# Dilated-branch scores: far-group matmuls widened to one pass each, with their second half folded into the distance table on the Vector engine

A Trainium2 kernel in raw Bass, reviewed for correctness before it was run.

## The reference

~~~python
import jax, jax.numpy as jnp
from jax import lax
import numpy as np
D_MODEL = 1024
BATCH = 1
SEQ = 512
DEPTH = 1
HEAD_DIM = 64
A_Q_HEADS = 8
A_KV_HEADS = 2
A_GROUP = A_Q_HEADS // A_KV_HEADS
B_GROUPS = ((128, 1), (512, 4), (2048, 16))
B_HEADS_PER_GROUP = 4
B_HEADS = B_HEADS_PER_GROUP * len(B_GROUPS)
GRID_W = 64
ROPE_THETA = 10000.0
Q_BLOCK = 128
N_EXPERTS = 16
EXPERT_FF = 1024
EC_CAPACITY_FACTOR = 2
NORM_EPS = 1e-6
NEG_INF = -1e30
A_Q_W = A_Q_HEADS * HEAD_DIM
A_KV_W = A_KV_HEADS * HEAD_DIM
B_W = B_HEADS * HEAD_DIM
B_OUT_W = B_HEADS_PER_GROUP * HEAD_DIM
N_IN = A_Q_W + 2 * A_KV_W + 3 * B_W + 2 * D_MODEL
kernel_name = "hybrid_gqa2drope_dilated_alibi_ecmoe"
def rms_norm(x, g):
    xf = x.astype(jnp.float32)
    y = xf * lax.rsqrt(jnp.mean(xf * xf, axis=-1, keepdims=True) + NORM_EPS)
    return (y * g.astype(jnp.float32)).astype(x.dtype)
def axial_rope_tables(seq):
    rows = seq // GRID_W
    row_id = jnp.repeat(jnp.arange(rows, dtype=jnp.float32), GRID_W)
    col_id = jnp.tile(jnp.arange(GRID_W, dtype=jnp.float32), rows)
    half = HEAD_DIM // 2
    inv_freq = 1.0 / (ROPE_THETA ** (jnp.arange(0, half, 2, dtype=jnp.float32) / half))
    ang_r = row_id[:, None] * inv_freq[None, :]
    ang_c = col_id[:, None] * inv_freq[None, :]
    return (jnp.cos(ang_r)[:, None, :], jnp.sin(ang_r)[:, None, :],
            jnp.cos(ang_c)[:, None, :], jnp.sin(ang_c)[:, None, :])
def _rotate(x, cos, sin):
    n = x.shape[-1] // 2
    x1, x2 = x[..., :n], x[..., n:]
    return jnp.concatenate([x1 * cos - x2 * sin, x2 * cos + x1 * sin], axis=-1)
def apply_axial_rope(x, tables):
    cos_r, sin_r, cos_c, sin_c = tables
    xf = x.astype(jnp.float32)
    half = HEAD_DIM // 2
    out = jnp.concatenate([_rotate(xf[..., :half], cos_r, sin_r),
                           _rotate(xf[..., half:], cos_c, sin_c)], axis=-1)
    return out.astype(x.dtype)
def axial_gqa_attention(q, k, v, q_g, k_g):
    bsz, seq, _ = q.shape
    q = rms_norm(q.reshape(bsz, seq, A_Q_HEADS, HEAD_DIM), q_g)
    k = rms_norm(k.reshape(bsz, seq, A_KV_HEADS, HEAD_DIM), k_g)
    v = v.reshape(bsz, seq, A_KV_HEADS, HEAD_DIM)
    tables = axial_rope_tables(seq)
    q = apply_axial_rope(q, tables) * (HEAD_DIM ** -0.5)
    k = apply_axial_rope(k, tables)
    q = q.reshape(bsz, seq, A_KV_HEADS, A_GROUP, HEAD_DIM)
    def block(s0):
        qb = lax.dynamic_slice_in_dim(q, s0, Q_BLOCK, axis=1)
        s = jnp.einsum('bqkgd,bskd->bkgqs', qb, k).astype(jnp.float32)
        p = jax.nn.softmax(s, axis=-1).astype(v.dtype)
        return jnp.einsum('bkgqs,bskd->bqkgd', p, v)
    starts = jnp.arange(seq // Q_BLOCK, dtype=jnp.int32) * Q_BLOCK
    o = lax.map(block, starts)
    return jnp.moveaxis(o, 0, 1).reshape(bsz, seq, A_Q_W)
def dilated_window_attention(q, k, v):
    bsz, seq, _ = q.shape
    n_g = len(B_GROUPS)
    q = q.reshape(bsz, seq, n_g, B_HEADS_PER_GROUP, HEAD_DIM) * (HEAD_DIM ** -0.5)
    k = k.reshape(bsz, seq, n_g, B_HEADS_PER_GROUP, HEAD_DIM)
    v = v.reshape(bsz, seq, n_g, B_HEADS_PER_GROUP, HEAD_DIM)
    qs = [q[:, :, gi] for gi in range(n_g)]
    ks = [k[:, :, gi] for gi in range(n_g)]
    vs = [v[:, :, gi] for gi in range(n_g)]
    slopes = jnp.exp2(-8.0 * jnp.arange(1, B_HEADS + 1, dtype=jnp.float32) / B_HEADS)
    slopes = slopes.reshape(n_g, B_HEADS_PER_GROUP)
    def block(s0):
        t = s0 + jnp.arange(Q_BLOCK, dtype=jnp.int32)
        outs, lses = [], []
        for gi, (window, dil) in enumerate(B_GROUPS):
            n_side = window // (2 * dil)
            off = np.arange(-n_side, n_side + 1, dtype=np.int32) * dil
            idx = t[:, None] + jnp.asarray(off)[None, :]
            valid = (idx >= 0) & (idx < seq)
            idxc = jnp.clip(idx, 0, seq - 1)
            qb = lax.dynamic_slice_in_dim(qs[gi], s0, Q_BLOCK, axis=1)
            kg = ks[gi][:, idxc]
            vg = vs[gi][:, idxc]
            s = jnp.einsum('bqhd,bqkhd->bhqk', qb, kg).astype(jnp.float32)
            s = s - slopes[gi][:, None, None] * jnp.abs(jnp.asarray(off, jnp.float32))[None, None, :]
            s = jnp.where(valid[None, None], s, NEG_INF)
            lse = jax.nn.logsumexp(s, axis=-1)
            p = jnp.exp(s - lse[..., None]).astype(vg.dtype)
            outs.append(jnp.einsum('bhqk,bqkhd->bqhd', p, vg))
            lses.append(lse)
        w = jax.nn.softmax(jnp.stack(lses, axis=0), axis=0)
        w = jnp.swapaxes(w, 2, 3)[..., None]
        o = jnp.sum(jnp.stack(outs, axis=0).astype(jnp.float32) * w, axis=0)
        return o.astype(v.dtype)
    starts = jnp.arange(seq // Q_BLOCK, dtype=jnp.int32) * Q_BLOCK
    o = lax.map(block, starts)
    return jnp.moveaxis(o, 0, 1).reshape(bsz, seq, B_OUT_W)
def expert_choice_swiglu(h, w_router, w_gate, w_up, w_down):
    bsz, seq, dm = h.shape
    cap = EC_CAPACITY_FACTOR * seq // N_EXPERTS
    aff = jax.nn.softmax(jnp.einsum('bsd,de->bse', h, w_router).astype(jnp.float32), axis=-1)
    g, idx = lax.top_k(jnp.swapaxes(aff, 1, 2), cap)
    xin = jax.vmap(lambda hb, ib: hb[ib])(h, idx)
    a = jnp.einsum('becd,edf->becf', xin, w_gate)
    u = jnp.einsum('becd,edf->becf', xin, w_up)
    y = jnp.einsum('becf,efd->becd', jax.nn.silu(a) * u, w_down) * g[..., None].astype(h.dtype)
    return jax.vmap(lambda ib, yb: jnp.zeros((seq, dm), yb.dtype).at[ib.reshape(-1)].add(yb.reshape(-1, dm)))(idx, y)
def setup_inputs(seed: int = 0) -> dict:
    key = jax.random.key(seed)
    ks = jax.random.split(key, 16)
    f32 = jnp.float32
    nrm = lambda k, shape, fan_in: jax.random.normal(k, shape, f32) * (fan_in ** -0.5)
    gain = lambda k, shape: 1.0 + 0.02 * jax.random.normal(k, shape, f32)
    return {
        "x": jax.random.normal(ks[0], (BATCH, SEQ, D_MODEL), f32),
        "norm1_g": gain(ks[1], (DEPTH, D_MODEL)),
        "w_in": nrm(ks[2], (DEPTH, D_MODEL, N_IN), D_MODEL),
        "b_gates": 0.1 * jax.random.normal(ks[3], (DEPTH, 2 * D_MODEL), f32),
        "q_norm_g": gain(ks[4], (DEPTH, HEAD_DIM)),
        "k_norm_g": gain(ks[5], (DEPTH, HEAD_DIM)),
        "w_o_a": nrm(ks[6], (DEPTH, A_Q_W, D_MODEL), A_Q_W),
        "w_o_b": nrm(ks[7], (DEPTH, B_OUT_W, D_MODEL), B_OUT_W),
        "w_out": nrm(ks[8], (DEPTH, D_MODEL, D_MODEL), D_MODEL),
        "norm2_g": gain(ks[9], (DEPTH, D_MODEL)),
        "w_router": nrm(ks[10], (DEPTH, D_MODEL, N_EXPERTS), D_MODEL),
        "w_gate": nrm(ks[11], (DEPTH, N_EXPERTS, D_MODEL, EXPERT_FF), D_MODEL),
        "w_up": nrm(ks[12], (DEPTH, N_EXPERTS, D_MODEL, EXPERT_FF), D_MODEL),
        "w_down": nrm(ks[13], (DEPTH, N_EXPERTS, EXPERT_FF, D_MODEL), EXPERT_FF),
        "normf_g": gain(ks[14], (D_MODEL,)),
    }
def reference(x, norm1_g, w_in, b_gates, q_norm_g, k_norm_g, w_o_a, w_o_b, w_out,
              norm2_g, w_router, w_gate, w_up, w_down, normf_g):
    splits = np.cumsum([A_Q_W, A_KV_W, A_KV_W, B_W, B_W, B_W, D_MODEL])
    for l in range(DEPTH):
        h = rms_norm(x, norm1_g[l])
        z = jnp.einsum('bsd,dn->bsn', h, w_in[l])
        qa, ka, va, qb, kb, vb, ga, gb = jnp.split(z, splits, axis=-1)
        gate_a = jax.nn.sigmoid(ga + b_gates[l, :D_MODEL])
        gate_b = jax.nn.sigmoid(gb + b_gates[l, D_MODEL:])
        ya = jnp.einsum('bsc,cd->bsd', axial_gqa_attention(qa, ka, va, q_norm_g[l], k_norm_g[l]), w_o_a[l])
        yb = jnp.einsum('bsc,cd->bsd', dilated_window_attention(qb, kb, vb), w_o_b[l])
        x = x + jnp.einsum('bsc,cd->bsd', gate_a * ya + gate_b * yb, w_out[l])
        x = x + expert_choice_swiglu(rms_norm(x, norm2_g[l]), w_router[l], w_gate[l], w_up[l], w_down[l])
    return rms_norm(x, normf_g)
_drawn_inputs = setup_inputs
def setup_inputs(seed=0):
    import zlib
    import numpy as np
    out = dict(_drawn_inputs(seed))
    spreads = {}
    factors = {'norm1_g': 7.175,
     'b_gates': 7.675,
     'q_norm_g': 8.0,
     'k_norm_g': 8.0,
     'norm2_g': 3.278,
     'normf_g': 2.876}
    for name, (base, spread) in spreads.items():
        noise = np.random.default_rng([zlib.crc32(name.encode()), seed]).standard_normal(out[name].shape)
        drawn = base * np.exp(spread * noise) if base else spread * noise
        out[name] = __import__('jax').numpy.asarray(drawn.astype(out[name].dtype))
    for name, factor in factors.items():
        out[name] = (out[name] * factor).astype(out[name].dtype)
    return out
~~~

## The kernel before

This version passed the check below.

Parts that the change does not touch are left out, as marked.

~~~python
import math
from contextlib import ExitStack
import numpy as np
import concourse.bass as bass
from concourse import mybir
ALU = mybir.AluOpType
ACT = mybir.ActivationFunctionType
F32 = mybir.dt.float32
F32R = mybir.dt.float32r
I32 = mybir.dt.int32
AX = mybir.AxisListType.X
P = 128
SEQ = 512
D = 1024
NT = SEQ // P
KC = D // P
HD = 64
A_HEADS, A_KV = 8, 2
B_GROUPS = ((128, 1), (512, 4), (2048, 16))
NG = len(B_GROUPS)
B_HPG = 4
B_HEADS = NG * B_HPG
A_Q_W, A_KV_W, B_W = A_HEADS * HD, A_KV * HD, B_HEADS * HD
NE = 16
FF = 1024
CAP = 2 * SEQ // NE
EPS = 1e-6
GRID_W = 64
ROPE_THETA = 10000.0
FAR = 1e32
HUGE = 3e38
NO_ROW = 4096
KIB = 1024
COL_A = 0
COL_BQ = A_Q_W + 2 * A_KV_W
COL_BK = COL_BQ + B_W
COL_BV = COL_BK + B_W
COL_GA = COL_BV + B_W
COL_GB = COL_GA + D
RING = 4
SLOTS = 16
FIRST_PARTED, LAST_PARTED = (*range(8, 17), 19, 20), (81, *range(90, 96))
EXTRA_HOMES = 4
EXTRA = {16: 16, 7: 17, 18: 18, 19: 19, 32: 18, 33: 19}
HALF_OUT = D // P // 2
SCALE = HD ** -0.5
SLOPES = [2.0 ** (-8.0 * (i + 1) / B_HEADS) for i in range(B_HEADS)]
def strips_in_order():
    out = [("a", i) for i in range((A_Q_W + 2 * A_KV_W) // P)]
    out += [("v", i) for i in (4, 5, 0, 1, 2, 3)]
    for hp in range(B_HPG // 2):
        out += [(kind, g, hp) for kind in "qk" for g in range(NG)]
    for j in range(KC):
        out += [("ga", j), ("gb", j), ("wo", j)]
    return out + [("out", i) for i in range(D // P)]
def encoder_block(nc, x, norm1_g, w_in, b_gates, q_norm_g, k_norm_g, w_o_a, w_o_b, w_out, norm2_g,
                  w_router, w_gate, w_up, w_down, normf_g, identity, rope, distance, slots, out):
    strips = strips_in_order()
    at = {s: n for n, s in enumerate(strips)}
# ... lines 60 to 65 left out
    OA, OB = A_Q_W // P, B_HPG * HD // P
# ... lines 67 to 73 left out
    w_lo = sb("w_lo", [RING, KC, P], 64, F32R)
    first_hi = sb("first_hi", [2, KC, P], 80, F32R)
    first_lo = sb("first_lo", [2, KC, P], 88, F32R)
    first_raw = sb("first_raw", [2, KC, P], 96)
    oT_hi = sb("oT_hi", [OA + OB, SEQ], 80, F32R)
    oT_lo = sb("oT_lo", [OA + OB, SEQ], 92, F32R)
    ident = sb("ident", [P], 104)
    small = sb("small", [256], 104.5)
    rope_t = sb("rope_t", [2, 2, NT, HD], 105.5)
    W0 = 111.5
    x_in = sb("x_in", [NT, D], W0)
    g1_row = sb("g1_row", [D], W0 + 24)
    ones = sb("ones", [P], 76)
    rope_in = sb("rope_in", [2, NT, HD], W0 + 16)
    t1 = sb("t1", [A_HEADS + A_KV, HD], W0 + 16)
    t2 = sb("t2", [A_HEADS + A_KV, HD], W0 + 18.5)
    pT = sb("pT", [2, NT, SEQ], W0)
    probs_a = [sb(f"probs_a{i}", [SEQ], W0 + 16 + 2 * i) for i in range(3)]
    probs_b = [sb(f"probs_b{i}", [SEQ + 2 * P], W0 + at_) for i, at_ in enumerate((16, 19, 56))]
    vB = sb("vB", [NT, B_W], W0 + 22)
    vA = sb("vA", [NT, A_KV_W], W0 + 34)
    qA = sb("qA", [A_HEADS, SEQ], W0 + 36, F32R)
    kA = sb("kA", [A_KV, 2, SEQ], W0 + 52, F32R)
    dist = sb("dist", [NT, SEQ + 2 * P], W0 + 36)
    pT_dil = sb("pT_dil", [2, 2, SEQ], W0 + 48)
    rotated = sb("rotated", [2, A_HEADS + A_KV, HD], W0)
    squares = sb("squares", [D], W0 + 60)
    zA = sb("zA", [NT, A_HEADS + A_KV, HD], W0 + 60)
    qB = sb("qB", [NG, 2, SEQ], W0 + 60, F32R)
    kB = sb("kB", [2, NG, 2, SEQ], W0 + 72, F32R)
    qB_next = sb("qB_next", [2, SEQ], 105.5, F32R)
    stage_e = sb("stage_e", [2, SEQ], W0 + 60)
    m_a = sb("m_a", [SEQ], W0 + 48)
    m_b = sb("m_b", [SEQ], W0 + 50)
    mT = sb("mT", [NT, 2, KC, P], W0 + 64, F32R)
    x2 = sb("x2", [NT, D], 80)
    out_hi = sb("out_hi", [HALF_OUT, KC, P], W0, F32R)
    out_lo = sb("out_lo", [HALF_OUT, KC, P], W0 + 16, F32R)
    squares2 = sb("squares2", [D], 105.5)
    h2T = sb("h2T", [2, KC, P], 96)
    LANES = 32 + NE
    aff_wide = sb("aff_wide", [NT, 32], 111)
    aff = aff_wide[:, :, 0:NE]
    aff_parts = sb("aff_parts", [NT, NE // 2, 3, 2], 110.25, F32R)
    pos = sb("pos", [NT, NE], 109.75)
    slot_id = sb("slot_id", [CAP], 110)
    logit = sb("logit", [NT, NE], 110.25)
    w_rt = sb("w_rt", [KC, NE], 110.5)
    w_rt_wide = sb("w_rt_wide", [KC, 32], W0 + 28)
# ... lines 123 to 134 left out
    HALF = KC // 2
    PART = HALF // 2
    END = PART // 2
# ... lines 138 to 162 left out
    last_y = sb("last_y", [D], 48)
    row_ids = sb("row_ids", [NT, 2], 105.28125, F32R)
    row_steps = sb("row_steps", [NT], 105.3125, I32)
    row_at = sb("row_at", [1], 105.34375, I32)
    repeated = small[:, 220:221]
    ones_row = sb("ones_row", [P], 111)
    junk = sb("junk", [2, SEQ], 105.5)
    g2 = small[:, 8:16]
    g2_rows = small[:, 192:200]
    bg = small[:, 16:32]
    ssq, rstd = small[:, 32:36], small[:, 36:40]
    neg_half = small[:, 40:80]
    ssqA, rstdA = small[:, 80:120], small[:, 120:160]
    nmax, rsum, rinv = small[:, 160:164], small[:, 164:168], small[:, 168:172]
    smax, ssum, sinv = small[:, 172:176], small[:, 176:180], small[:, 180:184]
    ssq_half = small[:, 184:192]
    gq, gk = sb("gq", [HD], W0 + 70), sb("gk", [HD], W0 + 70.25)
    with ExitStack() as ctx:
        def sem(name):
            return ctx.enter_context(nc.semaphore(name))
        psum = ctx.enter_context(nc.psum_tensor("psum", [P, 8, 512], F32))
        bank = [psum[:, i, :] for i in range(8)]
        scores_two = [psum[:, 2 * i:2 * i + 2, :].rearrange("p b n -> p (b n)")[:, 0:SEQ + 2 * P]
                      for i in range(2)]
        turned_two = [psum[:, 4 + 2 * i:6 + 2 * i, :].rearrange("p b (k i) -> p (b k) i", i=P)
                      for i in range(2)]
        g1_wide = psum[:, 2:4, :].rearrange("p b n -> p (b n)")
        pp = bank[0:4]
        tp = bank[4:8]
        ident_in = sem("ident_in")
        ones_set = sem("ones_set")
        g1_in = sem("g1_in")
        g1_spread = sem("g1_spread")
        rope_parts_in = sem("rope_parts_in")
        gains_in = sem("gains_in")
        x_tile_in = [sem(f"x_tile_in{c}") for c in range(NT)]
        dist_in = sem("dist_in")
        w_raw_in = [sem(f"w_raw_in{i}") for i in range(RING + 2)]
        w_split = sem("w_split")
        w_hi_done = sem("w_hi_done")
        neg_half_set = sem("neg_half_set")
        sumsq_done = sem("sumsq_done")
        pool_step = sem("pool_step")
        rstd_done = sem("rstd_done")
        x_normed = sem("x_normed")
        x_turned = sem("x_turned")
        hT_hi_done = sem("hT_hi_done")
        hT_lo_done = sem("hT_lo_done")
        proj_done = sem("proj_done")
        proj_read_act = sem("proj_read_act")
        proj_read_dve = sem("proj_read_dve")
        dve_step = sem("dve_step")
        first_gates_open = sem("first_gates_open")
        a_sumsq = sem("a_sumsq")
        a_rstd = sem("a_rstd")
        a_rotated = sem("a_rotated")
        a_turned = sem("a_turned")
        a_hi_done = sem("a_hi_done")
        a_lo_done = sem("a_lo_done")
        score_done = sem("score_done")
        nmax_done = sem("nmax_done")
        exp_done = sem("exp_done")
        probs_normed = sem("probs_normed")
        probs_turned = sem("probs_turned")
        pT_done = sem("pT_done")
        pv_done = sem("pv_done")
        o_hi_done = sem("o_hi_done")
        o_lo_done = sem("o_lo_done")
        col_hi_done = sem("col_hi_done")
        branch_done = sem("branch_done")
        gates_used = sem("gates_used")
        merged = sem("merged")
        silu_half = sem("silu_half")
        m_hi_done = sem("m_hi_done")
        m_lo_done = sem("m_lo_done")
        w_slot_in = [sem(f"w_slot_in{i}") for i in range(SLOTS + EXTRA_HOMES)]
        w_slot_used = [sem(f"w_slot_used{i}") for i in range(SLOTS + EXTRA_HOMES)]
        router_in = sem("router_in")
        gf_in = sem("gf_in")
        ones_row_set = sem("ones_row_set")
        gf_spread = sem("gf_spread")
        gf_done = sem("gf_done")
        sumsq2 = sem("sumsq2")
        rstd2 = sem("rstd2")
        xn_hi_done = sem("xn_hi_done")
        xn_lo_done = sem("xn_lo_done")
# ... lines 249 to 309 left out
        NA = A_HEADS * NT
        RES0 = g_at[("res", 0, 0)]
        N_COL = 2 * NG * 2
        N_TOK = 4 * NT
# ... lines 314 to 339 left out
        HALVES = [(w, h, e) for e in range(2) for h in range(2) for w in (w_gate, w_up)]
        HALVES += [(w_down, h, e) for e in range(2) for h in range(2)]
        PAIRS = NE // 2
# ... lines 343 to 352 left out
        N_PARTS = 2 * len(HALVES) * PAIRS
        tenants = [[m for m in range(N_PARTS) if place_of(m) == i] for i in range(SLOTS + EXTRA_HOMES)]
        LAST_DOWN = N_PARTS - 8
# ... lines 356 to 374 left out
        N_COL_A = 2 * NG + 1
        A_LEAD = 6
        A_FILL = [min(N_COL_A * KC, A_LEAD + 2 + (i + 1) * (N_COL_A * KC - A_LEAD - 2) // (NA - 1)) for i in range(NA)]
        O_READ, O_LOW = (10, 19, 26), (11, 21, NA)
        A_LOWS = (5, 7, 10, 16, 20, 26)
        B_HIGHS, B_LOWS = (NA + 4, NA + 6, NA + 7), (NA + 6, NA + 7, NA + 8)
        B_FILL = ([2, 3, 4, 5, 7, 8, 8, 8], [3, 6, 7, 8, 11, 14, 16, 16])
        Q_BANKS, K_BANK = (0, 1, 3, 0), 2
        A_READ = [("q", 0), ("q", 1), ("q", 2), ("k", 0), ("q", 3), ("k", 1)]
# ... lines 384 to 389 left out
        def filled_at(plan, g):
            return next(i for i, steps in enumerate(plan) if steps >= KC * (g + 1))
        def q_of(hp, hh, g):
            if hp and g == 0:
                return qB_next[:, hh, :]
# ... lines 395 to 401 left out
        BY_ACT = 3 * P
        LOW_BY_POOL = [(2, 1), (3, 0), (3, 1)]
# ... lines 404 to 407 left out
        HALVED = 2
# ... lines 409 to 550 left out
        def _(pool):
# ... lines 552 to 559 left out
            def power(sums, into, n, width, done):
                settle(pool.tensor_scalar(into, sums, 1.0 / width, EPS, ALU.mult, ALU.add))
                pool.tensor_tensor(into, into, neg_half[:, 0:n], ALU.pow).then_inc(done, 1)
            def power_of_sum(c):
                pool.wait_ge(ssq3, c + 1)
                settle(pool.tensor_scalar(rstd[:, c:c + 1], ssq[:, c:c + 1], 1.0, EPS, ALU.mult, ALU.add))
                pool.tensor_tensor(rstd[:, c:c + 1], rstd[:, c:c + 1], neg_half[:, 0:1], ALU.pow).then_inc(rstd3, 1)
            def rstd_of_x(c):
# ... lines 568 to 575 left out
            for c in range(NT):
                pool.wait_ge(sumsq2, c + 1)
                if c == NT - 1:
                    pool.wait_ge(sumsq2, NT + 1)
                    settle(pool.tensor_tensor(ssq[:, c:c + 1], ssq[:, c:c + 1], ssq_half[:, 0:1], ALU.add))
                power(ssq[:, c:c + 1], rstd[:, c:c + 1], 1, D, rstd2)
            pool.wait_ge(logits_done, NT)
# ... lines 583 to 608 left out
        def _(act_):
# ... lines 610 to 640 left out
            act_.dma_start(rope_in[:, :, :, :], rope).then_inc(rope_parts_in, 16)
            for dst, src in ((gq, q_norm_g), (gk, k_norm_g)):
                act_.dma_start(dst[:, :], src[0].partition_broadcast(P)).then_inc(rope_parts_in, 16)
            square_x(3)
            high_hT(1)
# ... lines 646 to 673 left out
            def load_gains():
                for dst, src in ((g2, norm2_g[0]), (bg, b_gates[0])):
                    act_.dma_start(dst, src.rearrange("(k p) -> p k", p=P),
                                   allow_slow_non_contiguous=True).then_inc(gains_in, 16)
                act_.dma_start(g2_rows, norm2_g[0].rearrange("(h p k) -> p h k", h=2, p=P),
                               allow_slow_non_contiguous=True).then_inc(gains_in, 16)
            def load_router():
                act_.dma_start(w_rt[:, :, :], w_router[0].rearrange("(k p) e -> p k e", p=P)).then_inc(router_in, 16)
# ... lines 682 to 707 left out
            def read_probs(u):
                head, c = divmod(u, NT)
                cols = slice(P * c, P * c + P)
                if head >= 2:
                    act_.wait_ge(pv_done, head // 2)
                act_.wait_ge(probs_turned, u + 1)
                last = act_.activation(pT[:, head % 2, :, cols],
                                       tp[(0, 3)[u % 2]][:, :].rearrange("p (k i) -> p k i", i=P), ACT.Copy)
                if u >= NA:
                    last = act_.activation(pT_dil[:, head % 2, :, cols],
                                           tp[1][:, 0:2 * P].rearrange("p (g i) -> p g i", i=P), ACT.Copy)
                last.then_inc(pT_done, 1)
            def read_o(i):
                act_.wait_ge(pv_done, i + 1)
                act_.activation(oT_hi[:, i, :], tp[2][:, :], ACT.Copy).then_inc(o_hi_done, 1)
            def high_col(g, hh):
                _, kind, grp, hp = col_groups[g]
                act_.wait_ge(proj_done, N_TOK + g + 1)
                src = bank[bank_of[N_TOK + g]]
                half = slice(HD * hh, HD * hh + HD)
                other = slice(HD - HD * hh, 2 * HD - HD * hh)
                if kind == "q":
                    last = act_.activation(q_of(hp, hh, grp)[half, :], src[half, :], ACT.Copy,
                                           scale=SCALE / SLOPES[2 * hp + hh])
                else:
                    act_.activation(kB[half, hh, grp, 0, :], src[half, :], ACT.Copy)
                    last = act_.activation(kB[other, hh, grp, 1, :], src[half, :], ACT.Copy)
                last.then_inc(col_hi_done, 1)
            for u in range(NA + 4):
                if u < NA:
                    soft_exp(u, SEQ, pp[u % 3][:, :])
                    if u == 3 * NA // 4:
                        act_.dma_start(dist[:, :, :], distance).then_inc(dist_in, 16)
                if 2 <= u < NA + 2:
                    read_probs(u - 2)
                for g in range(N_COL_A):
                    filled = filled_at(A_FILL, g)
                    if u == (filled + 2 if g < N_COL_A - 1 else NA + 1):
                        high_col(g, 0)
                    if u == (filled + 3 if g < N_COL_A - 1 else NA + 1):
                        high_col(g, 1)
                    if u == filled + 4 and g < 2 * KC // RING:
                        split_hi(at[col_groups[g][1:]] + RING)
                if u in (1, 2):
                    split_hi(13 + u)
                if u in O_READ:
                    read_o(O_READ.index(u))
            for hp in range(2):
                first, end = NA + 2 * NT * hp, NA + 2 * NT * (hp + 1)
                if hp:
                    for g in range(2 * NG + 2, 4 * NG):
                        high_col(g, 0)
                        high_col(g, 1)
                        split_hi(at[col_groups[g][1:]] + RING)
                    read_o(OA)
                for u in range(first, end + 2):
                    if u == NA + 1:
                        read_o(OA - 1)
# ... lines 766 to 934 left out
        def _(pe):
# ... lines 936 to 940 left out
            def keep_clock(n, into=tp[1]):
                for _ in range(n):
                    pe.matmul(into[:, 0:P], ident[:, :], ident[:, :], start=True, stop=True)
            def turn_x(c):
                width = KC // pieces(c)
# ... lines 946 to 1033 left out
            for _ in range(10):
                pe.matmul(bank[1][:, 0:P], ones[:, :], ones[:, :], start=True, stop=True)
            pe.wait_ge(g1_in, 16)
            for f in range(2):
                pe.matmul(bank[2 + f][:, :], ones[0:1, :], g1_row[0:1, SEQ * f:SEQ * f + SEQ],
                          start=True, stop=True).then_inc(g1_spread, 1)
            pe.wait_ge(ident_in, 16)
            keep_clock(3, bank[1])
# ... lines 1042 to 1052 left out
            turn_a(0)
            tok_group("v", 0, 2)
            turn_a(1)
            tok_group("v", 0, 3, 0, HALF)
            turn_a(2)
            tok_group("v", 0, 3, HALF, KC)
            turn_a(3)
            def scores_a(u):
                h, c = divmod(u, NT)
                for kind, i, first in (("k", 0, 0), ("q", 3, 2), ("k", 1, 2 * NT)):
                    if u == first:
                        pe.wait_ge(a_hi_done, a_read(kind, i))
                        pe.wait_ge(a_lo_done, a_read(kind, i))
                if u >= 3:
                    pe.wait_ge(exp_done, u - 2)
                for v in range(2):
                    mm = pe.matmul(pp[u % 3][:, :], qA[:, h, P * c:P * c + P],
                                   kA[:, h // (A_HEADS // A_KV), v, :], start=(v == 0), stop=(v == 1))
                mm.then_inc(score_done, 1)
            def scores_b(u):
                head, c = divmod(u - NA, NT)
                cols = slice(P * c, P * c + P)
                if u >= NA + 2:
                    pe.wait_ge(nmax_done, u - 1)
                for g in range(NG):
                    dst = scores_two[u % 2][:, 0:SEQ] if g == 0 else \
                        scores_two[u % 2][:, SEQ + P * (g - 1):SEQ + P * g]
                    for v in range(2):
                        keys = kB[:, head % 2, g, v, :] if g == 0 else kB[:, head % 2, g, v, cols]
                        mm = pe.matmul(dst, q_of(head // 2, head % 2, g)[:, cols], keys, start=(v == 0), stop=(v == 1))
                mm.then_inc(score_done, 1)
            def turn_probs(u):
                pe.wait_ge(probs_normed, u + 1)
                if u >= NA:
                    pe.wait_ge(pT_done, u)
                    for g in range(2):
                        pe.transpose(tp[1][:, P * g:P * g + P],
                                     probs_of(u)[:, SEQ + P * g:SEQ + P * g + P], ident[:, :])
                elif u >= 2:
                    pe.wait_ge(pT_done, u - 1)
                for k in range(NT):
                    t = pe.transpose(tp[(0, 3)[u % 2]][:, P * k:P * k + P],
                                     probs_of(u)[:, P * k:P * k + P], ident[:, :])
                t.then_inc(probs_turned, 1)
            def values_a(i):
                pe.wait_ge(pT_done, 2 * NT * (i + 1))
                if i:
                    pe.wait_ge(o_lo_done, i)
                kv = 2 * i // (A_HEADS // A_KV)
                for k in range(NT):
                    for hh in range(2):
                        mm = pe.matmul(tp[2][HD * hh:HD * hh + HD, :], vA[:, k, HD * kv:HD * kv + HD],
                                       pT[:, hh, k, :], start=(k == 0), stop=(k == NT - 1))
                mm.then_inc(pv_done, 1)
            def values_b(hp):
                pe.wait_ge(pT_done, NA + 2 * NT * (hp + 1))
                pe.wait_ge(o_lo_done, OA + hp)
                for k in range(NT):
                    for hh in range(2):
                        v0 = HD * (2 * hp + hh)
                        pe.matmul(tp[2][HD * hh:HD * hh + HD, :], vB[:, k, v0:v0 + HD], pT[:, hh, k, :],
                                  start=(k == 0), stop=False, skip_group_check=True)
                for g in range(1, NG):
                    for c in range(NT):
                        for hh in range(2):
                            v0 = HD * (g * B_HPG + 2 * hp + hh)
                            cols = slice(P * c, P * c + P)
                            mm = pe.matmul(tp[2][HD * hh:HD * hh + HD, cols], vB[:, c, v0:v0 + HD],
                                           pT_dil[:, hh, g - 1, cols], start=False, stop=(g == NG - 1),
                                           skip_group_check=True)
                mm.then_inc(pv_done, 1)
            cols_a = [(g, at[g[1:]]) for g in col_groups[:N_COL_A]]
# ... lines 1125 to 1135 left out
            pe.wait_ge(exp_done, NA)
            pe.wait_ge(proj_read_dve, 2 * NG)
            for hp in range(2):
                todo = [(g, at[g[1:]]) for g in col_groups[N_COL_A:N_COL_A + 1]] if hp == 0 else \
# ... lines 1140 to 1164 left out
                if hp == 0:
                    for g in col_groups[3 * NG:]:
                        col_group(g, at[g[1:]])
                    pe.wait_ge(proj_read_dve, 2 * NG + 2)
                    values_b(0)
                    pe.wait_ge(proj_read_dve, 4 * NG)
                else:
                    col_steps(("gate", 1, 0), at[("ga", 1)], KC // 2, KC)
# ... lines 1173 to 1228 left out
            def add_four(c):
                pe.wait_ge(four_parts_read, 1 + c // 2)
                pe.wait_ge(four_sum_set, 1)
                pe.matmul(bank[logit_bank[c]][:, 0:NE], four_parts[:, c % 2, :], four_sum[:, :], start=True, stop=True)\
                    .then_inc(logits_done, 1)
            def turn_aff(j):
# ... lines 1235 to 1280 left out
            pe.wait_ge(within_done, 1)
            pe.matmul(bank[1][:, 0:2 * NE], later[:, :], within[:, :, :, NT - 1], start=True, stop=False,
                      skip_group_check=True)
            pe.matmul(bank[1][:, NE:2 * NE], all_rows[:, :], within[:, 0, :, NT - 1], start=False, stop=True,
                      skip_group_check=True).then_inc(route_turned, 1)
            def gather_slots(p, into):
                pe.wait_ge(pick_done, NT + p)
# ... lines 1288 to 1429 left out
            def spread_gf():
# ... lines 1431 to 1433 left out
                for f in range(2):
                    pe.matmul(bank[2 + f][:, :], ones_row[0:1, :], gf_row[0:1, SEQ * f:SEQ * f + SEQ],
                              start=True, stop=True).then_inc(gf_spread, 1)
            def pair_rows(into):
                pe.wait_ge(pick_done, NT + PAIRS - 1)
# ... lines 1439 to 1493 left out
            def add_last_y(f):
                pe.wait_ge((y_hi_done, y_lo_done)[f], 4 * (PAIRS - 1) + 1)
                pe.matmul(row_sum(f), same[:, :], last_y[:, SEQ * f:SEQ * f + SEQ],
                          start=False, stop=True, skip_group_check=True).then_inc(scattered, 1)
            pe.wait_ge(added, 8 * (PAIRS - 1))
            gather_rows(0, 0)
# ... lines 1500 to 1526 left out
        def _(dve):
# ... lines 1528 to 1565 left out
            for n, g in enumerate((gq, gk)):
# ... lines 1567 to 1569 left out
                for b in range(2):
                    dst = rope_t[:, n, 1, :, :].rearrange("p c (a b i) -> p c a b i", a=2, b=2)[:, :, :, b, :]
                    src = rope_in[:, 1, :, :].rearrange("p c (a b i) -> p c a b i", a=2, b=2)[:, :, :, b, :]
                    last = dve.tensor_tensor(dst, src, g_b[:, :, 1 - b, :].unsqueeze(1)
                                             .to_broadcast([P, NT, 2, HD // 4]), ALU.mult)
            settle(last)
            NH = A_HEADS + A_KV
# ... lines 1577 to 1592 left out
            for c in range(NT):
# ... lines 1594 to 1598 left out
                settle(dve.tensor_tensor(t1[:, :, :], zA[:, c], zA[:, c], ALU.mult))
                dve.tensor_reduce(ssqA[:, NH * c:NH * c + NH], t1[:, :, :], AX, ALU.add).then_inc(a_sumsq, 1)
            dve.wait_ge(a_sumsq, NT)
            for c in range(NT):
# ... lines 1603 to 1619 left out
                if c >= 2:
                    dve.wait_ge(a_turned, c - 1)
                dve.tensor_tensor(rotated[:, c % 2, :, :], t1[:, :, :], t2[:, :, :], ALU.add).then_inc(a_rotated, 1)
                dve.wait_ge(a_rotated, c + 1)
                if c >= 2:
# ... lines 1625 to 1637 left out
            def low_col(g, hh):
# ... lines 1639 to 1643 left out
                if kind == "q":
                    q = q_of(hp, hh, grp)
                    last = dve.scalar_tensor_tensor(q[other, :], src[half, :], SCALE / SLOPES[2 * hp + hh],
                                                    q[half, :].bitcast(F32), ALU.mult, ALU.subtract)
                else:
                    hi = kB[half, hh, grp, 0, :].bitcast(F32)
                    dve.tensor_tensor(kB[other, hh, grp, 0, :], src[half, :], hi, ALU.subtract)
                    last = dve.tensor_tensor(kB[half, hh, grp, 1, :], src[half, :], hi, ALU.subtract)
                if hh:
                    last.then_inc(proj_read_dve, 1)
            for u in range(NA + 5):
                if u < NA:
                    dve.wait_ge(score_done, u + 1)
                    dve.tensor_reduce(column(nmax, u), pp[u % 3][:, :], AX, ALU.max, negate=True)\
                        .then_inc(nmax_done, 1)
                if 1 <= u <= NA:
                    norm_probs(u - 1, SEQ)
                for g in range(N_COL_A):
                    filled = filled_at(A_FILL, g)
                    if u == (filled + 3 if g < N_COL_A - 1 else NA + 2):
                        low_col(g, 0)
                    if u == (filled + (6 if g == N_COL_A - 3 else 4) if g < N_COL_A - 1 else NA + 3):
                        low_col(g, 1)
                if u == 2:
                    low_k(1)
                if u in A_LOWS:
                    split_lo(14 + A_LOWS.index(u))
                if u in O_LOW:
                    low_o(O_LOW.index(u))
            dve.wait_ge(dist_in, 16)
            for hp in range(2):
                first, end = NA + 2 * NT * hp, NA + 2 * NT * (hp + 1)
                if hp:
                    for g in range(2 * NG + 2, 4 * NG):
                        low_col(g, 0)
                        low_col(g, 1)
                        split_lo(at[col_groups[g][1:]] + RING)
                for u in range(first, end + 2):
                    if u == first + 1:
                        if hp == 0:
                            norm_probs(first, SEQ + 2 * P)
                        low_o(OA - 1 + hp)
                    if u < end:
                        head, c = divmod(u - NA, NT)
                        dve.wait_ge(score_done, u + 1)
                        wait_probs_free(dve, u)
                        dve.tensor_tensor_reduce(probs_of(u)[:, :], scores_two[u % 2], dist[:, c, :],
                                                 -SLOPES[head], HUGE, ALU.add, ALU.min,
                                                 column(nmax, u)).then_inc(nmax_done, 1)
                    if first + 1 - hp < u <= end:
                        norm_probs(u - 1, SEQ + 2 * P)
                    if hp == 0:
                        filled = first + filled_at(B_FILL[0], 0)
                        if u == filled + 3:
                            low_col(N_COL_A, 0)
                            low_col(N_COL_A, 1)
                        if u in B_LOWS:
                            split_lo(at[col_groups[2 * KC // RING + B_LOWS.index(u)][1:]] + RING)
                        if u == filled + 4:
                            split_lo(at[col_groups[N_COL_A][1:]] + RING)
                    for g in range(2) if hp else ():
                        if u == first + filled_at(B_FILL[1], g) + 2:
                            split_lo(at[("ga", 0)] + g + RING)
            low_o(OA + 1)
            for j in range(KC):
                if j == KC - 1:
                    for n in range(at[("out", 1)], at[("out", HALF_OUT)]):
                        split_lo(n)
                    dve.wait_ge(proj_read_act, N_TOK + 2 * (j + 1))
# ... lines 1713 to 1725 left out
                dve.wait_ge(gates_used, 2 * (j + 1))
                dve.tensor_tensor(m_a[:, :], m_a[:, :], m_b[:, :], ALU.add).then_inc(merged, 1)
                if j < KC - 1:
                    split_lo(at[("wo", j)] + RING)
# ... lines 1730 to 1734 left out
            def add_residual(p, c):
# ... lines 1736 to 1740 left out
                part = x2[:, c, P * first:P * (first + width)]
                dve.tensor_tensor(part, part, bank[bank_of[n]][:, 0:P * width], ALU.add).then_inc(proj_read_dve, 1)
            def read_h2(c, n=None, k0=HALF, k1=KC):
                dve.wait_ge(x2_turned, c + 1 if n is None else n)
# ... lines 1745 to 1749 left out
            def route_max(c):
                dve.wait_ge(logits_done, c + 1)
                settle(dve.tensor_reduce(smax[:, c:c + 1], bank[logit_bank[c]][:, 0:NE], AX, ALU.max, negate=True))
                dve.wait_ge(rstd2, c + 1)
                dve.tensor_scalar(logit[:, c, :], bank[logit_bank[c]][:, 0:NE], smax[:, c:c + 1], rstd[:, c:c + 1],
                                  ALU.add, ALU.mult).then_inc(smax_done, 1)
            def route_norm(c):
                dve.wait_ge(sexp_done, c + 1)
# ... lines 1758 to 1773 left out
            dve.memset(w_rt_wide[:, :, NE:32], 0.0).then_inc(w_rt_gap_set, 1)
            dve.tensor_reduce(four_sum[:, :], ident[:, :].rearrange("p (j e) -> p e j", j=4)[:, 0:NE, :], AX, ALU.add)\
                .then_inc(four_sum_set, 1)
            dve.tensor_copy(w_rt_wide[:, :, 0:NE], w_rt[:, :, :]).then_inc(w_rt_scaled, 1)
# ... lines 1778 to 1800 left out
            dve.wait_ge(masks_set, 5)
            dve.tensor_tensor_scan(later[:, 1:P], ident[:, 0:P - 1], ident[:, 0:P - 1], 0.0, ALU.add, ALU.max)\
                .then_inc(later_done, 1)
            dve.wait_ge(route_turned, 1)
# ... lines 1805 to 1822 left out
            flat = [t[:, :, :, :].rearrange("p a e c -> p (a e c)") for t in (same_row, above, within)]
            dve.tensor_tensor_scan(flat[2], flat[0], flat[1], 0.0, ALU.mult, ALU.add).then_inc(within_done, 1)
            dve.wait_ge(within_done, 1)
            dve.wait_ge(route_turned, 3)
            wide = [P, 2 * NE, NT]
            settle(dve.tensor_tensor(rank[:, :, :, :].rearrange("p a e c -> p (a e) c"),
                                     within[:, :, :, :].rearrange("p a e c -> p (a e) c").bitcast(F32),
                                     bank[1][:, 0:2 * NE].unsqueeze(2).to_broadcast(wide), ALU.add))
            settle(dve.tensor_tensor(rank[:, :, :, :], rank[:, :, :, :], above[:, :, :, :], ALU.mult))
            dve.tensor_tensor(pos[:, :, :].rearrange("p c e -> p e c"), rank[:, 0, :, :], rank[:, 1, :, :], ALU.add)\
                .then_inc(pos_done, 1)
            dve.wait_ge(pos_done, 1)
# ... lines 1835 to 1854 left out
            def read_slots(p, src):
                dve.wait_ge(slots_gathered, p + 1)
                for e in range(2):
                    for f in range(2):
                        dve.tensor_reduce(slot_vals[CAP * f:CAP * f + CAP, p % 2, e, :],
                                          src[CAP * e:CAP * e + CAP, 0:6].rearrange("p (v s) -> p v s", s=2),
                                          AX, ALU.add).then_inc(slot_aff_done, 1)
                dve.wait_ge(slot_aff_done, 4 * (p + 1))
                vals = slot_vals[:, p % 2, :, :].rearrange("p e v -> p (e v)")
# ... lines 1864 to 1868 left out
            def read_pairing(src):
                dve.wait_ge(give_turned, PAIRS)
                dve.tensor_copy(same[:, :], src[:, 0:P])
                dve.tensor_copy(row_at[0:CAP, :], src[0:CAP, P:P + 1])
                settle(dve.tensor_reduce(repeated[CAP:P, :], src[CAP:P, 0:CAP], AX, ALU.add))
                dve.scalar_tensor_tensor(row_at[CAP:P, :], repeated[CAP:P, :], float(NO_ROW), src[CAP:P, P:P + 1],
                                         ALU.mult, ALU.add).then_inc(give_done, 1)
            def activate(i):
                a = act[:, i % 2, :]
# ... lines 1878 to 1886 left out
            def low_y(p, e):
                for f in range(2):
                    dve.wait_ge(y_hi_done, 4 * p + 2 * e + f + 1)
                    rows, cols = slice(CAP * e, CAP * e + CAP), slice(SEQ * f, SEQ * f + SEQ)
                    dve.tensor_tensor(y_lo[rows, cols], bank[4 + e][CAP * f:CAP * f + CAP, :],
                                      y_hi[rows, cols].bitcast(F32), ALU.subtract).then_inc(y_lo_done, 1)
            def add(p, tiles=range(NT)):
                for n in range(2 * tiles[0], 2 * tiles[-1] + 2):
                    c, f = divmod(n, 2)
# ... lines 1896 to 1898 left out
                    if p:
                        dve.tensor_tensor(part, part, bank[added_bank(c, f)][:, :], ALU.add).then_inc(added, 1)
                        continue
                    if n == 0:
                        wait_part_used(dve, 32)
                        wait_part_used(dve, 33)
                    dve.tensor_tensor(by_rows(c, f, x2), bank[added_bank(c, f)][:, :].rearrange("p (i k) -> p i k", k=HALF),
                                      by_parts(c, f, xn_hi), ALU.add).then_inc(added, 1)
            def by_rows(c, f, rows):
                return rows[:, c, SEQ * f:SEQ * f + SEQ].rearrange("p (i k) -> p i k", k=HALF)
# ... lines 1909 to 1984 left out
_INS = ["x", "norm1_g", "w_in", "b_gates", "q_norm_g", "k_norm_g", "w_o_a", "w_o_b", "w_out", "norm2_g",
        "w_router", "w_gate", "w_up", "w_down", "normf_g"]
def shape_constants():
# ... lines 1988 to 2009 left out
    slots = np.tile(np.arange(1, CAP + 1, dtype=f), (P, 1))
    return {"identity": np.eye(P, dtype=f), "rope": rope.reshape(P, 2, NT, HD), "distance": distance,
            "slots": slots}
def kernel(**inputs):
# ... lines 2014 to 2018 left out
    for name, a in given.items():
        arrays[f"in_{name}"] = a
        args[name] = nc.dram_tensor(f"in_{name}", a.shape, mybir.dt.from_np(a.dtype), kind="ExternalInput").ap()
    out = nc.dram_tensor("out", (1, SEQ, D), F32, kind="ExternalOutput").ap()
# ... lines 2023 to 2026 left out
~~~

## The change

The two dilated groups each used two 128-column accumulating matmuls per score tile. The new code issues one 256-column matmul per group, so that the two key parts land side by side in a PSUM bank, and lets the Vector engine add the second part to the distance bias while the PE still computes the local group. A clean copy of the far distances, which are the same for every tile, is kept in a 1 KiB buffer `far`, so that the far columns of `dist` can be rewritten each trip. `score_done` now counts twice per dilated tile, once for the far bank and once for the local bank.

~~~diff
--- before.py
+++ after.py
@@ -94,8 +94,9 @@
     vA = sb("vA", [NT, A_KV_W], W0 + 34)
     qA = sb("qA", [A_HEADS, SEQ], W0 + 36, F32R)
     kA = sb("kA", [A_KV, 2, SEQ], W0 + 52, F32R)
     dist = sb("dist", [NT, SEQ + 2 * P], W0 + 36)
+    far = sb("far", [2 * P], W0 + 59)
     pT_dil = sb("pT_dil", [2, 2, SEQ], W0 + 48)
     rotated = sb("rotated", [2, A_HEADS + A_KV, HD], W0)
     squares = sb("squares", [D], W0 + 60)
     zA = sb("zA", [NT, A_HEADS + A_KV, HD], W0 + 60)
@@ -183,8 +184,9 @@
         psum = ctx.enter_context(nc.psum_tensor("psum", [P, 8, 512], F32))
         bank = [psum[:, i, :] for i in range(8)]
         scores_two = [psum[:, 2 * i:2 * i + 2, :].rearrange("p b n -> p (b n)")[:, 0:SEQ + 2 * P]
                       for i in range(2)]
+        far_two = [psum[:, 2 * i + 1, :].rearrange("p (v g n) -> p v g n", v=2, g=2) for i in range(2)]
         turned_two = [psum[:, 4 + 2 * i:6 + 2 * i, :].rearrange("p b (k i) -> p (b k) i", i=P)
                       for i in range(2)]
         g1_wide = psum[:, 2:4, :].rearrange("p b n -> p (b n)")
         pp = bank[0:4]
@@ -220,8 +222,9 @@
         a_hi_done = sem("a_hi_done")
         a_lo_done = sem("a_lo_done")
         score_done = sem("score_done")
         nmax_done = sem("nmax_done")
+        far_added = sem("far_added")
         exp_done = sem("exp_done")
         probs_normed = sem("probs_normed")
         probs_turned = sem("probs_turned")
         pT_done = sem("pT_done")
@@ -737,8 +740,9 @@
                 if u < NA:
                     soft_exp(u, SEQ, pp[u % 3][:, :])
                     if u == 3 * NA // 4:
                         act_.dma_start(dist[:, :, :], distance).then_inc(dist_in, 16)
+                        act_.dma_start(far[:, :], distance[:, 0, SEQ:SEQ + 2 * P]).then_inc(dist_in, 16)
                 if 2 <= u < NA + 2:
                     read_probs(u - 2)
                 for g in range(N_COL_A):
                     filled = filled_at(A_FILL, g)
@@ -1073,14 +1077,15 @@
                 head, c = divmod(u - NA, NT)
                 cols = slice(P * c, P * c + P)
                 if u >= NA + 2:
                     pe.wait_ge(nmax_done, u - 1)
-                for g in range(NG):
-                    dst = scores_two[u % 2][:, 0:SEQ] if g == 0 else \
-                        scores_two[u % 2][:, SEQ + P * (g - 1):SEQ + P * g]
-                    for v in range(2):
-                        keys = kB[:, head % 2, g, v, :] if g == 0 else kB[:, head % 2, g, v, cols]
-                        mm = pe.matmul(dst, q_of(head // 2, head % 2, g)[:, cols], keys, start=(v == 0), stop=(v == 1))
+                for g in range(1, NG):
+                    mm = pe.matmul(far_two[u % 2][:, :, g - 1, :], q_of(head // 2, head % 2, g)[:, cols],
+                                   kB[:, head % 2, g, :, cols], start=True, stop=True)
+                mm.then_inc(score_done, 1)
+                for v in range(2):
+                    mm = pe.matmul(scores_two[u % 2][:, 0:SEQ], q_of(head // 2, head % 2, 0)[:, cols],
+                                   kB[:, head % 2, 0, v, :], start=(v == 0), stop=(v == 1))
                 mm.then_inc(score_done, 1)
             def turn_probs(u):
                 pe.wait_ge(probs_normed, u + 1)
                 if u >= NA:
@@ -1669,9 +1674,9 @@
                 if u in A_LOWS:
                     split_lo(14 + A_LOWS.index(u))
                 if u in O_LOW:
                     low_o(O_LOW.index(u))
-            dve.wait_ge(dist_in, 16)
+            dve.wait_ge(dist_in, 16 * 2)
             for hp in range(2):
                 first, end = NA + 2 * NT * hp, NA + 2 * NT * (hp + 1)
                 if hp:
                     for g in range(2 * NG + 2, 4 * NG):
@@ -1684,9 +1689,14 @@
                             norm_probs(first, SEQ + 2 * P)
                         low_o(OA - 1 + hp)
                     if u < end:
                         head, c = divmod(u - NA, NT)
-                        dve.wait_ge(score_done, u + 1)
+                        dve.wait_ge(score_done, NA + 2 * (u - NA) + 1)
+                        dve.tensor_tensor(dist[:, c, SEQ:SEQ + 2 * P],
+                                          far_two[u % 2][:, 1, :, :].rearrange("p g n -> p (g n)"), far[:, :],
+                                          ALU.add).then_inc(far_added, 1)
+                        dve.wait_ge(far_added, u - NA + 1)
+                        dve.wait_ge(score_done, NA + 2 * (u - NA) + 2)
                         wait_probs_free(dve, u)
                         dve.tensor_tensor_reduce(probs_of(u)[:, :], scores_two[u % 2], dist[:, c, :],
                                                  -SLOPES[head], HUGE, ALU.add, ALU.min,
                                                  column(nmax, u)).then_inc(nmax_done, 1)
~~~

## The check

The check is the build for the chip, then a run in the instruction-level simulator with its race detector on. The run must end, and the outputs must be finite and agree with the reference within bounds. The ways it can end:

A. it passes
B. a data race: two accesses to the same memory (SBUF, PSUM or DRAM) that nothing orders, a PSUM bank conflict among them
C. a semaphore race: a wait that different increments can meet, or an increment or clear that is not ordered with a wait and can change what the wait sees
D. deadlock or hang: instructions wait on each other for ever, whether the build finds the cycle, the simulator stops, or the run times out
E. NaN or inf turns up in an output or on the way
F. wrong values: finite, but they differ from the reference by more than the check allows
G. a read of memory that was never written or still holds another tile's data, or an access out of bounds
H. the build refuses the kernel: no space, an operand or instruction that the hardware rules do not allow, or a check of the builder such as low-precision accumulation
I. the chip stops the program with an error

## The review, before the run

**Placement of `far` (least trusted).** Offsets in `sb` are KiB per partition. `far` is `[2 * P]` fp32, 1 KiB, at `W0 + 59`, so it occupies W0+59 to W0+60.

Among the dilated-phase buffers this is a real gap. `dist` is 36–48, `pT_dil` is 48–56, `probs_b[2]` is 56–59 and `qB` starts at 60.

The axial branch uses the same region earlier. `kA = sb("kA", [A_KV, 2, SEQ], W0 + 52, F32R)` is 2·2·512·4 bytes = 8 KiB, so W0+52 to W0+60. Its last 2 KiB row, 58–60, is `kA[:, 1, 1, :]`. `far` therefore lies exactly on `kA[:, 1, 1, 256:512]`.

**When `far` is written.** The Activation engine issues the load at `u == 3 * NA // 4`. With NA = 8·4 = 32, that is u = 24, inside the axial loop.

The old `dist` load is safe there. It covers 36–48, which is `qA` heads 0 to 5 (2 KiB each), and u = 24 is head 6. By then `soft_exp(24)` follows the maximum and the scores of tile 24, so heads 0 to 5 have been read.

`kA` is different. `scores_a` reads `kA[:, h // (A_HEADS // A_KV), v, :]`, and heads 4 to 7 use index 1. Tiles u = 25 to 31 still read `kA[:, 1, 1, :]`, all 512 columns, at v = 1.

**What orders the two.** PE waits `exp_done >= u - 2`, `a_hi_done` and `a_lo_done`; none of them concerns the DMA. The only wait on `dist_in` shown is the Vector engine's `dve.wait_ge(dist_in, 16 * 2)`, after its axial loop.

On the other side, the DMA start follows only work up to tile 24. Scores 25 and 26 may already be running when it is issued. Scores 28 to 31 need `exp_done` of 26 or more, so they come after issue but are not tied to landing. A DMA write and PE reads of the same bytes are unordered.

If the write lands first, half the columns of the v = 1 product use distance values, which may include magnitude `FAR = 1e32`, so heads 6 and 7 would also be numerically wrong. The race detector should speak first. The load would have to wait for the last axial score, or `far` would need another home.

**`dist_in` counts.** Two loads add 16 each and the wait is for 32, the full total. Safe.

**`score_done` counts.** The axial tiles give 32. Tile u then gives 32 + 2(u−32) + 1 after the far matmuls and + 2 after the local ones. Both Vector waits match, and PE is the only incrementer shown.

**PSUM layout.** `far_two[i]` splits bank 2i+1 as (v, g, n). v = 0 is columns 0–255, which are columns 512–767 of `scores_two[i]` in group order. v = 1 is columns 256–511. Matmul output `[P, 2, 128]` matches the moving operand `kB[:, head % 2, g, :, cols]`.

**Accumulation bits.** Both far matmuls use `start=True, stop=True` in one bank. The Trainium skill's page "PSUM — Partial Sum Buffer" says a starting matmul clears the bits of the bank, not its data, and neither group accumulates afterwards. Safe.

**Bank conflict.** The new `tensor_tensor` reads bank 2i+1 while PE writes bank 2i. The reduce waits for the second increment. Reuse two tiles later waits `nmax_done >= u - 1`, which follows both reads. Safe.

**`dist` rewritten per trip.** The write is followed by `dve.wait_ge(far_added, u - NA + 1)` before the reduce reads it. The earlier read of the same c is four tiles back on the same engine, and that engine's wait on `far_added` in the trip after it covers it. Safe.

**Tile 0's distances for all c.** The far values use key tile c for query tile c, so tiles are residues mod 4 and the offsets depend on the row pair only. Safe by the geometry, though `shape_constants` is not shown.

**Numerics and operands.** The order of the fp32 additions changes, which is harmless. Only one PSUM input per Vector instruction. Safe.

Chances: A 4%, B 88%, C 1%, D 1%, E 1%, F 3%, G 1%, H 1%, I 0%.

Forecast: B.

## The result

The version failed with a data race.

~~~text
RaceCondition: Single-core race (core 0)
WRITE(far_80) without proper synchronization with prior op READ(kA_78) which is PE instruction #743, but this WRITE is only synchronized with PE instructions through #734. The current op is SDMA packets on HWDGE queue of Activation (qActDynamicHW) engines 0,1,2,3,4,5,6,7,8,9,10,11,12,13,14,15 (#11 on engine 0).
Prior Instruction I-2545 :  PE Matmult out=[dt.float32@psum_set+512:[[4096, 128], [1, 512]]] in=[dt.float32r@kA_78_set+1536:[[2048, 128], [1, 512]], dt.float32r@qA_77_set+3200:[[4096, 128], [1, 128]]] start_tensor_calc=False stop_tensor_calc=True tile_size=(128, 128) tile_position=(0, 0)  update:S[score_done]++1
Current Instruction I-993 : ACT DMACopy out=[dt.float32@far_80_set:[[256, 128], [1, 256]]] in=[dt.float32@in_distance_set+512:[[3072, 128], [1, 256]]] queue=qActDynamicHW mode=Copy oob_is_err=True cce_op=AluOpType.bypass single_packet=False ant_dge_precooked=True  update:S[dist_in]+=16
~~~

## The repair

A later version passed the same check. Against the failing version:

~~~diff
--- before.py
+++ after.py
@@ -735,19 +735,18 @@
                 else:
                     act_.activation(kB[half, hh, grp, 0, :], src[half, :], ACT.Copy)
                     last = act_.activation(kB[other, hh, grp, 1, :], src[half, :], ACT.Copy)
                 last.then_inc(col_hi_done, 1)
             for u in range(NA + 4):
                 if u < NA:
                     soft_exp(u, SEQ, pp[u % 3][:, :])
                     if u == 3 * NA // 4:
                         act_.dma_start(dist[:, :, :], distance).then_inc(dist_in, 16)
-                        act_.dma_start(far[:, :], distance[:, 0, SEQ:SEQ + 2 * P]).then_inc(dist_in, 16)
                 if 2 <= u < NA + 2:
                     read_probs(u - 2)
                 for g in range(N_COL_A):
                     filled = filled_at(A_FILL, g)
                     if u == (filled + 2 if g < N_COL_A - 1 else NA + 1):
                         high_col(g, 0)
                     if u == (filled + 3 if g < N_COL_A - 1 else NA + 1):
                         high_col(g, 1)
                     if u == filled + 4 and g < 2 * KC // RING:
@@ -1669,19 +1668,20 @@
                         low_col(g, 0)
                     if u == (filled + (6 if g == N_COL_A - 3 else 4) if g < N_COL_A - 1 else NA + 3):
                         low_col(g, 1)
                 if u == 2:
                     low_k(1)
                 if u in A_LOWS:
                     split_lo(14 + A_LOWS.index(u))
                 if u in O_LOW:
                     low_o(O_LOW.index(u))
-            dve.wait_ge(dist_in, 16 * 2)
+            dve.wait_ge(dist_in, 16)
+            settle(dve.tensor_copy(far[:, :], dist[:, 0, SEQ:SEQ + 2 * P]))
             for hp in range(2):
                 first, end = NA + 2 * NT * hp, NA + 2 * NT * (hp + 1)
                 if hp:
                     for g in range(2 * NG + 2, 4 * NG):
                         low_col(g, 0)
                         low_col(g, 1)
                         split_lo(at[col_groups[g][1:]] + RING)
                 for u in range(first, end + 2):
                     if u == first + 1:
~~~

## Which parts matter

Each of these was run through the same check:

- only the part of the repair at lines 744 to 744 (from `act_.dma_start(far[:, :], distance[:, 0, SEQ:SEQ + 2 * P]).then_inc(di`) of the failing version: deadlocked ("DeadlockException: Deadlock detected! / simulate(): machine quiescent with 19 timeline(s) still parked — deadlock: /   core 0 I-1057: parked on SemWait { wait: SyncWait { sync_type: semaphore, id: 139, ant_name: Some("nmax_done"), wait_mode: sem_ge_imm, wait_value: Some(33), wait_reg: None }, receive_overhead_ns: 4 }")
- only the part of the repair at lines 1678 to 1678 (from `dve.wait_ge(dist_in, 16 * 2)`) of the failing version: failed with a data race, as before

## Why

**The fault.** Two lines together cause it. The first is `far = sb("far", [2 * P], W0 + 59)`, 1 KiB per partition, W0+59 to W0+60. The second is `act_.dma_start(far[:, :], distance[:, 0, SEQ:SEQ + 2 * P]).then_inc(dist_in, 16)`, issued inside the axial loop.

`kA = sb("kA", [A_KV, 2, SEQ], W0 + 52, F32R)` is 2·2·512·4 bytes = 8 KiB, so it fills W0+52 to W0+60. Its last row, `kA[:, 1, 1, :]`, is W0+58 to W0+60. `far` covers the second half of that row.

**The order of events.** NA = 8·4 = 32, so `u == 3 * NA // 4` is u = 24, the first tile of head 6. Heads 4 to 7 use kv index 1, so tiles 25 to 31 still need the row.

The message fits this number for number:
- The read is at `kA_78_set+1536`. A kv index takes 2·512 = 1024 elements, so 1536 is kv 1, v 1. It reads 512 elements, 1536 to 2047; `far` is 1792 to 2047.
- The stationary operand is at `qA_77_set+3200`. 3200 = 6·512 + 128, which is head 6, c = 1, so u = 25.
- The output is `psum_set+512`, bank 1, and 25 % 3 = 1.

The message says that the load is ordered only behind PE work through #734, while the read is #743. The Activation engine had waited for nothing that covers tile 25's scores when it issued the load.

The `dist` load one line above has the same issue point and is harmless. It covers W0+36 to W0+48, which is `qA` elements 0 to 3071, heads 0 to 5. The issue point was right for those bytes and wrong for `kA`'s.

**The repair.** It deletes the load, puts the wait back to 16, and fills `far` on the Vector engine with `settle(dve.tensor_copy(far[:, :], dist[:, 0, SEQ:SEQ + 2 * P]))` after that engine's axial loop. In that loop, trip u = 31 ran `dve.wait_ge(score_done, u + 1)`, which is 32. That increment sits on the last axial score matmul, so every read of `kA` is over before the copy. The overlap of addresses remains, but the two uses now follow each other. This is a cure and not a silencing. The copy also precedes the first trip that rewrites the far columns of `dist`.

**The parts.** Deleting only the load removes the race but leaves `dve.wait_ge(dist_in, 16 * 2)` with a single increment of 16. In code order the Vector engine reaches that wait before its reduction for tile 32, which would raise `nmax_done` to 33. PE's `pe.wait_ge(nmax_done, u - 1)` asks for 33 at u = 34. So PE waits for the Vector engine, which waits for a load that no longer exists. The printed park, I-1057, is also a wait for 33 on `nmax_done`, but its id lies shortly after the Activation engine's I-993 and well before PE's I-2545 of tile 25, so it is probably the Activation engine waiting for the same reduction, in code left out; the parks of PE and of the Vector engine are not printed.

Adding only the copy and the smaller wait keeps the load, and the race stays. The deletion therefore removes the race. The other lines supply `far` by another path and bring the wait into line with one load.

The new matmuls, the split of `score_done` and `far_added` are untouched by the repair, and the repaired version passed with them. By the code shown, a home for `far` outside every buffer still in use would remove the overlap, and a wait for the last axial score before the load, with both moved behind `soft_exp(31)`, would order the two; neither was run.

The evidence does not settle whether the outputs of the failing version would have been wrong.

## On a chip

Yes, it can do harm: nothing orders the load against the score matmuls of tiles 25 to 31, so distance values may replace half of the key row that they read, and heads 6 and 7 would come out wrong without an error. This rests on the code's addresses and waits, and on the Trainium skill's page "Trainium Architecture — The Big Picture", which calls unsynchronised access to the same memory a real hazard; how often the load would land early was not measured.

## The review in hindsight

The review named the fault, its lines and its letter. The deciding step was to check the new buffer against the earlier phase as well as against its neighbours in the dilated phase: "`far` therefore lies exactly on `kA[:, 1, 1, 256:512]`". It then asked separately for each of the two loads which bytes were dead at u = 24. The tool's read, head 6, c = 1, kv 1, v 1, is tile 25, the first one the review listed as still needing the row.

One closure was weaker than the rest. "Tile 0's distances for all c" was called safe "by the geometry", though the table is built in lines left out. The repaired version copies the same tile 0 columns and passed, which supports the conclusion.

## What to carry to other kernels

When a new buffer is placed at a hand-chosen address, compute the byte range of every other buffer that covers it in every phase, not only of the buffers live beside it later. A load added next to an existing one does not inherit its safety: find the last reader of the new load's own bytes and the wait that puts the load behind it. When a load on a counted semaphore is removed, recount every wait on that semaphore; a wait that still counts the removed load can stop for ever, as in the half repair here.
